# A change to a kernel

A Trainium2 kernel in Tile. Each change is traced through the code before it is run; then its result is given, and at the end why.

## The inputs

From the reference program:

~~~python
D_MODEL = 1024
BATCH = 1
SEQ = 512
DEPTH = 1
EPS = 1e-6
POOL_WINDOWS = (2, 4, 8, 16)
POOL_GROUPS = 4
POOL_WIDTH = D_MODEL // 2
POOL_GROUP_DIM = POOL_WIDTH // POOL_GROUPS
DN_HEADS = 8
DN_HEAD_DIM = 128
DN_WIDTH = DN_HEADS * DN_HEAD_DIM
CONV_WIDTH = 4
CHUNK = 64
PEER_HEADS = 8
N_KEYS = 128
N_EXPERTS = N_KEYS * N_KEYS
PEER_TOPK = 16
PEER_HALF = 128
PEER_QUERY_DIM = 2 * PEER_HALF
PEER_BLOCK = 64
SPLIT_POINTS = (
    POOL_WIDTH,
    POOL_WIDTH + 3 * DN_WIDTH,
    POOL_WIDTH + 4 * DN_WIDTH,
    POOL_WIDTH + 4 * DN_WIDTH + DN_HEADS,
    POOL_WIDTH + 4 * DN_WIDTH + 2 * DN_HEADS,
    POOL_WIDTH + 4 * DN_WIDTH + 2 * DN_HEADS + D_MODEL,
)
IN_COLS = POOL_WIDTH + 4 * DN_WIDTH + 2 * DN_HEADS + 2 * D_MODEL
HEAD_DIM = 64
NSA_HEADS = 8
NSA_KV_HEADS = 2
SWA_HEADS = 8
SWA_KV_HEADS = 2
CMP_BLOCK = 32
CMP_STRIDE = 16
CMP_HIDDEN = 256
SLC_BLOCK = 64
N_SELECT = 16
NSA_WINDOW = 512
SWA_WINDOW = 128
Q_BLOCK = 128
RMS_EPS = 1e-6
NEG = -1e30
def setup_inputs(seed=0):
    out = dict(first_inputs(seed))
    for name, value in second_inputs(seed + 1).items():
        if name != "x":
            out[name + "_2"] = value
    return out
def setup_inputs(seed=0):
    import zlib
    import numpy as np
    out = dict(_drawn_inputs(seed))
    spreads = {}
    factors = {'b_ada_2': 4.03, 'g_post_2': 2.67, 'pe_cmp_k_2': 64.0, 'pe_cmp_v_2': 8.0}
    for name, (base, spread) in spreads.items():
        noise = np.random.default_rng([zlib.crc32(name.encode()), seed]).standard_normal(out[name].shape)
        drawn = base * np.exp(spread * noise) if base else spread * noise
        out[name] = __import__('jax').numpy.asarray(drawn.astype(out[name].dtype))
    for name, factor in factors.items():
        out[name] = (out[name] * factor).astype(out[name].dtype)
    return out
~~~

## The kernel

This version passes the check below. Parts that the changes do not touch are left out, as marked.

~~~python
from contextlib import ExitStack
import numpy as np
import concourse.bass as bass
import concourse.tile as tile
from concourse import mybir
from concourse._compat import with_exitstack
F32 = mybir.dt.float32
F16 = mybir.dt.float16
BF16 = mybir.dt.bfloat16
I32 = mybir.dt.int32
U32 = mybir.dt.uint32
AF = mybir.ActivationFunctionType
ALU = mybir.AluOpType
AX = mybir.AxisListType
PSUM = bass.MemoryType.PSUM
DRAM = bass.MemoryType.DRAM
P = 128
S = 512
D = 1024
KD = 8
NH = 8
# ... lines 22 to 24 left out
PAIRS = [(a, b) for a in range(16) for b in range(16) if (a + 1) * (b + 1) <= 16]
GSC = 16384.0
NPAIR = len(PAIRS)
FIRST = [16, 24, 29, 33, 36, 38, 40, 42, 43, 44, 45, 46, 47, 48, 49, 1000]
PAIR_ROWS = [(0, 1, 16), (1, 1, 8), (2, 1, 5), (3, 1, 4), (4, 1, 3), (5, 3, 2), (8, 8, 1)]
PC = {}
# ... lines 31 to 51 left out
def shape_constants():
    p = np.arange(P)
    c1 = np.zeros((P, NC1), np.float32)
    def put(c, t, name, v):
        o, w = t[name]
        v = np.asarray(v, np.float32)
        c[: v.shape[0], o:o + w] = v.reshape(v.shape[0], w)
# ... lines 59 to 63 left out
    for l in range(7):
        b = 1 << l
        i, j = p[:, None] // b, p[None, :] // b
        lv.append((i % 2 == 1) & (j == i - 1))
# ... lines 68 to 83 left out
    put(c2, C2, "cmp_valid", (np.arange(4)[None] * 128 + p[:, None] >= 31))
    for name, v in (("slope", slopes), ("nslope", -slopes), ("islope", 1 / slopes)):
        put(c2, C2, name, np.broadcast_to(v[None], (P, 8)))
    put(c2, C2, "qs", 0.125 / slopes[np.arange(4)[None] + 4 * (p[:, None] // 64)])
    step = np.append(np.diff([0] + FIRST)[:15], 0)
    c3 = np.concatenate([np.repeat(v, 8) for v in (np.array(FIRST), step, np.arange(16))] + [np.repeat(np.arange(P), 2)])
# ... lines 90 to 98 stand in the diff
GS, GJ, GT = (0,) * 8 + (1, 1, 1, 1), 200, (0, 0)
K0 = 6.0
URGENT = {"d1": (0, 0), "d": (50, 50), "u": (50, 50)}
TK = (1.5, 1.1, 1.0, 0.8)
@with_exitstack
def tile_model(ctx: ExitStack, tc: tile.TileContext, A, out, dbg=None, stop=None):
# ... lines 105 to 109 left out
    V, G, T = nc.vector, nc.gpsimd, nc.tensor
    side = [V]
    act = nc.scalar.activation
    cp = ctx.enter_context(tc.tile_pool(name="consts", bufs=1))
    res = ctx.enter_context(tc.tile_pool(name="resid", bufs=1))
    xp = ctx.enter_context(tc.tile_pool(name="xparts", bufs=1))
    smp = ctx.enter_context(tc.tile_pool(name="small", bufs=2))
    wp = ctx.enter_context(tc.tile_pool(name="wstream", bufs=1))
    banks = {}
    def psum_pools(stack, **sizes):
        banks.clear()
        for name, bufs in sizes.items():
            banks[name] = stack.enter_context(tc.tile_pool(name="ps" + name, bufs=bufs, space=PSUM))
    ps1 = ExitStack()
    psum_pools(ps1, pm=3, pa=4, pt=1)
    drp = ctx.enter_context(tc.tile_pool(name="dram", bufs=1, space=DRAM))
    phase = ExitStack()
    pools = {}
    def slab(name, shape=(P, 512), dt=F32):
        if pools["s"] is None:
            return pools["x"].tile([P, D], F32, tag="ring", name=name, bufs=RING)[:, :512]
        return pools["s"].tile(list(shape), dt, tag="slab", name=name)
    def ptile(name, shape, dt=F32):
        return pools["p"].tile(list(shape), dt, tag="p", name=name)
    def pm(name="pm", shape=(P, 512)):
        return banks["pm"].tile(list(shape), F32, tag="pm", name=name)
    def pa(name="pa", shape=(P, 512)):
        return banks["pa"].tile(list(shape), F32, tag="pa", name=name)
    hT = res.tile([P, KD, S], F32, name="hT")
    for i in range(4):
        nc.sync.dma_start(hT[:, 2 * i:2 * i + 2, :], A["xT"][:, 2 * i:2 * i + 2, :])
    pc = cp.tile([P, NPC], F32, name="pc")
    nc.scalar.dma_start(pc, A["pc"])
    c1 = cp.tile([P, NC1], F32, name="c1")
    nc.sync.dma_start(c1, A["c1"])
    c3 = cp.tile([P, 5 * P], F16, name="c3")
# ... lines 146 to 165 left out
    def pow2(ss, n, nm):
        sb = ss.bitcast(BF16)
        q = "pt" if "pt" in banks else "pm"
        ps = banks[q].tile([P, 1], F32, tag=q, name="ps_ss")
        for u in range(n):
            T.matmul(ps, ones_b, sb[:, 2 * u + 1:2 * u + 2], start=(u == 0), stop=(u == n - 1))
        mi = smp.tile([P, 1], I32, tag="mi", name="mi", bufs=4)
        V.tensor_scalar(mi, ps.bitcast(I32), 1, 0x7F800000, op0=ALU.logical_shift_right, op1=ALU.bitwise_and)
        sc = smp.tile([P, 2], I32, tag="sc" + nm, name="sc" + nm, bufs=(6 if nm == "w" else 1))
        V.tensor_scalar(sc[:, 0:1], mi, -1.0, float(204 << 23), op0=ALU.mult, op1=ALU.add)
        side[0].tensor_scalar(sc[:, 1:2], mi, 1.0, float(50 << 23), op0=ALU.mult, op1=ALU.add)
        f = sc.bitcast(F32)
        return f[:, 0:1], f[:, 1:2]
    seq, place = [], {}
    def plan(key, src, n, kind, group=None, usplit=False):
        place[key] = len(seq)
        seq.append(dict(key=key, src=src, n=n, kind=kind, group=group or key, usplit=usplit))
    plan("ab", A["w_ab"], 320, "split")
    for u in range(26):
        plan(("in", u), A["w_in"][u], 2048, "split")
        if u >= 14:
            plan(("ada", u - 14), A["w_ada"][u - 14], 2048, "raw")
    for u in range(2):
        plan(("pool_up", u), A["w_pool_up"][u], 2048, "split", group="pool_up")
    for u in range(4):
        plan(("dn_up", u), A["w_dn_up"][u], 2048, "split")
# ... lines 192 to 231 stand in the diff
        plan(("in2", u), A["w_in2"][u], 2048, "split")
    for src in range(2):
        plan(("in2", 2 + src), A["w_in2"][2 + src], 2048, "split")
    for u in range(4, 15):
        plan(("in2", u), A["w_in2"][u], 2048, "split")
    for u in range(2):
        plan(("nsa", u), A["w_o_nsa"][u], 2048, "split")
    for u in range(15, 19):
        plan(("in2", u), A["w_in2"][u], 2048, "split")
    for u in range(2):
        plan(("swa", u), A["w_o_swa"][u], 2048, "split")
    for u in range(4):
        plan(("out", u), A["w_out"][u], 2048, "split")
    members = {}
    for e in seq:
        members.setdefault(e["group"], []).append(e)
    at = {"load": 0, "stat": 0, "split": 0}
    LOAD, STAT, SPLIT = 3, 3, 1
    gstat = {}
    rq = {"t": -K0, "in": 0, "out": 0}
    def advance(i, loads=False, split=0):
        while at["load"] <= min(i + LOAD, len(seq) - 1):
            e = seq[at["load"]]
            e["raw"] = wp.tile([P, 2048], F32, tag="raw", name="raw", bufs=4)
            nc.sync.dma_start(e["raw"][:, :e["n"]], e["src"])
            at["load"] += 1
        if loads:
            return
        def stat():
            e = seq[at["stat"]]
            at["stat"] += 1
            if e["kind"] == "raw":
                return
            m = members[e["group"]]
            j = m.index(e)
            if j == 0:
                gstat[e["group"]] = smp.tile([P, 4], F32, tag="ss", name="ss", bufs=4)
            junk = wp.tile([P, 2048], BF16, tag="junk", name="junk", bufs=1)
            ss = gstat[e["group"]]
            act(junk[:, :e["n"]], e["raw"][:, :e["n"]], AF.Square, accum_out=ss[:, j:j + 1])
            if j == len(m) - 1:
                s, inv = pow2(ss, len(m), "w")
                for x in m:
                    x["s"], x["inv"] = s, inv
        def split_unit():
            e = seq[at["split"]]
            if e["kind"] != "raw":
                n = e["n"]
# ... lines 280 to 286 stand in the diff
                e["sp"] = sp
            at["split"] += 1
        def ahead(k):
            key = seq[at[k]]["key"]
            name = "d1" if key[0] == "d" and (key[1] < R1 or key[1] // 2 in order[1:2]) else key[0]
            p = URGENT.get(name, (0, 0))[k == "split"]
            return tc.high_priority(p) if p else ExitStack()
        while at["stat"] <= min(i + STAT, len(seq) - 1):
            with ahead("stat"):
                stat()
        while at["split"] <= min(i + (split or SPLIT), len(seq) - 1):
            if seq[at["split"]]["kind"] != "raw" and "s" not in seq[at["split"]]:
                break
            with ahead("split"):
                split_unit()
    def need(key):
        i = place[key]
        advance(i)
        e = seq[i]
        assert e["kind"] == "raw" or "sp" in e, key
        return e
    def raw(key):
        e = need(key)
        return e["raw"][:, :e["n"]]
    def descale(e, isx, k=1.0):
        d = smp.tile([P, 1], F32, tag="dsc", name="dsc", bufs=6)
        side[0].tensor_scalar(d, e["inv"], isx, k, op0=ALU.mult, op1=ALU.mult)
        return d
    def mm3(ps, wh, wl, xh, xl, start, stop):
        T.matmul(ps, wh, xh, start=start, stop=False)
        T.matmul(ps, wh, xl, start=False, stop=False)
        T.matmul(ps, wl, xh, start=False, stop=stop)
    def proj3(ps, e, o, x):
        w = e["sp"].rearrange("p a (c k m) -> p a c k m", c=2, k=KD)
        for k in range(KD):
            mm3(ps, w[:, 0, o, k], w[:, 1, o, k], x[k][0], x[k][1], k == 0, k == KD - 1)
    def norm_add(nm, x, w=None, eng=V):
        n = x.shape[-1]
        sq = slab("sq")[:, :n]
        act(sq, x, AF.Square, scale=1.0 if w is None else w)
        if "acc" in nm:
            eng.tensor_tensor(nm["acc"], nm["acc"], sq, op=ALU.add)
        else:
            nm["acc"] = sq
    def norm_cols(nm):
        nt = nm["acc"].shape[-1] // P
        ps = pa("ps_n", (P, 4))
# ... lines 334 to 336 left out
    def rstd_cols(v):
        r = smp.tile([P, 4], F32, tag="rstd", name="rstd", bufs=6)[:, 0:v.shape[-1]]
        act(r, v, AF.Sqrt, bias=epsc, scale=1.0 / D)
        V.reciprocal(r, r)
        return r
    def cols_bcast(r):
        nt = r.shape[-1]
        ps = pa("ps_nb")
        for i in range(nt):
            T.matmul(ps[:, i * P:i * P + P], r[:, i:i + 1].to_broadcast([P, P]), ident, start=True, stop=True)
        return ps[:, 0:nt * P]
    def weight_bound(wcol, n, nm):
        jk = smp.tile([P, 16], F32, tag="wbj", name="wbj", bufs=1)
        ss = smp.tile([P, 4], F32, tag="wbs", name="wbs", bufs=1)
        V.scalar_tensor_tensor(jk[:, :n], wcol, 1.0, wcol, op0=ALU.mult, op1=ALU.mult, accum_out=ss[:, 0:1])
        return pow2(ss, 1, nm)
    def norm3_scale(wname, nm):
        w = pcol(wname)
        s, inv = weight_bound(w, 8, nm)
# ... lines 356 to 361 left out
    def norm3(nm, sl, ws, each=None, pool=False):
# ... lines 363 to 384 left out
    pools["s"] = phase.enter_context(tc.tile_pool(name="slab1", bufs=22))
    pools["q"] = phase.enter_context(tc.tile_pool(name="q8", bufs=6))
# ... lines 387 to 391 left out
    ws, isx, _ = norm3_scale("mix_norm_w", "m")
    norm3(nrm, slice(0, S), ws, pool=True)
# ... lines 394 to 396 left out
        ps = pm("ps_in")
# ... lines 398 to 405 left out
    ps = pm("ps_ab")
# ... lines 407 to 420 left out
    def delta_gen(half, q4, k4, v4_):
        h0 = half * 4
        st = None
        yield
        for n in range(NCH):
# ... lines 426 to 429 left out
            cb = lambda t: t[:, n, h0:h0 + 4, None].to_broadcast([P, 4, P])
# ... lines 431 to 435 left out
            for r in range(4):
                g1 = gcol[:, n, h0 + r:h0 + r + 1]
# ... lines 438 to 451 left out
            L = d2
# ... lines 453 to 477 left out
            for l in range(1, 7):
                lm = slab("lm")
                G.tensor_tensor(v4(lm), v4(L), lb(l), op=ALU.mult)
                px = pa("ps_x")
# ... lines 482 to 520 left out
            if n < NCH - 1:
# ... lines 522 to 524 left out
                s2 = slab("st")
# ... lines 526 to 531 left out
                st = s2
# ... lines 533 to 544 left out
        V.scalar_tensor_tensor(ab_[r8], xa_[r8], 0.0, ab_[r8], op0=ALU.max, op1=ALU.add)
# ... lines 546 to 564 left out
        V.tensor_tensor(becol, ecol_g, bcol, op=ALU.mult)
# ... lines 566 to 606 left out
    for _ in range(GJ):
# ... lines 608 to 611 left out
    nc.scalar.dma_start(crow, bass.AP(tensor=A["c"].tensor, offset=A["c"].offset, ap=[[0, P], [1, D]]))
# ... lines 613 to 621 left out
        ps, dsc = in_tile(24 + g)
        steps(1, GT[0])
        t = slab("xa")
        act(t, ps, AF.Copy, scale=dsc)
# ... lines 626 to 631 left out
    def pool_sum(g):
# ... lines 633 to 635 left out
        while sh < win_:
            s2 = slab("psum")
# ... lines 638 to 648 left out
        ps = pa("ps_pool")
        T.matmul(ps, pwt[:, g, :], pds[g], start=True, stop=True)
        o = pds[g]
        act(o, ps, AF.Copy, scale=pcol("pool_scale")[:, g:g + 1])
# ... lines 653 to 656 left out
        act(hi, v, AF.Copy, scale=s)
        V.scalar_tensor_tensor(lo, v, s, hi, op0=ALU.mult, op1=ALU.subtract)
    for h in range(NH):
        ps, dsc = in_tile(28 + h)
# ... lines 661 to 683 left out
        ps = pa("ps_rb")
# ... lines 685 to 689 left out
        G.tensor_tensor(z, z, o, op=ALU.mult)
# ... lines 691 to 694 left out
        ps, dsc = in_tile(36 + j)
# ... lines 696 to 701 left out
        act(t, ps, AF.Sigmoid, scale=dsc)
# ... lines 703 to 747 left out
        V.tensor_scalar(c[:, 1:2], e["inv"], inv, 2.0 ** 16, op0=ALU.mult, op1=ALU.mult)
# ... lines 749 to 751 left out
    for u in range(2):
# ... lines 753 to 756 left out
        for c in range(4):
# ... lines 758 to 760 left out
            dt_ = u * 4 + c
            V.scalar_tensor_tensor(gates[dt_], ps, dsc, gates[dt_], op0=ALU.mult, op1=ALU.mult)
    merged = []
    for u in range(4):
# ... lines 765 to 769 left out
        for c in range(2):
            dt_ = u * 2 + c
# ... lines 772 to 780 left out
    ws2, isx2, (s_w, inv_w) = norm3_scale("ffn_norm_w", "f")
    nrm = [{}, {}]
    dscs = {}
    def mix(u, c, sl):
        e = need(("mix", u))
        if u not in dscs:
            dscs[u] = descale(e, rg[:, 1:2])
        o = xs[u * 2 + c][:, sl]
        ps = pm("ps_mo")[:, :sl.stop - sl.start]
        proj3(ps, e, c, [(a[:, sl], b[:, sl]) for a, b in merged])
        V.scalar_tensor_tensor(o, ps, dscs[u], o, op0=ALU.mult, op1=ALU.add)
        for i, h in enumerate((HA, HB)):
# ... lines 793 to 797 left out
    for u in range(2):
        for c in range(2):
            mix(u, c, slice(0, S))
# ... lines 801 to 812 left out
    px = phase.enter_context(tc.tile_pool(name="px", bufs=1))
    pools["x"] = px
    side[0] = G
    stage1 = ExitStack()
    s1 = stage1.enter_context(tc.tile_pool(name="stage1", bufs=1))
    pools["s"] = stage1.enter_context(tc.tile_pool(name="slab2", bufs=14))
    keys = raw("keys").rearrange("p (j m) -> p j m", j=16)
    xrow = px.tile([P, D], F32, tag="row", name="xrow")
    for i in range(2):
        act(xrow[:, i * 512:i * 512 + 512], xps[i], AF.Copy, scale=isx2)
    xnd = [(a[:, P:], b[:, P:]) for a, b in xn]
    vi = s1.tile([P, 2048], F32, name="vi")
    val = vi[:, 0:1024].rearrange("p (t f h k) -> p t f h k", t=4, f=2, h=NH)
    idx = vi.bitcast(U32)[:, 1024:2048].rearrange("p (t f h k) -> p t f h k", t=4, f=2, h=NH)
    def top16(items):
        for v, w, bv, bi in items:
            V.max(bv[:, 0:8], v)
        for v, w, bv, bi in items:
            V.max_index(bi[:, 0:8], bv[:, 0:8], v)
        for v, w, bv, bi in items:
            V.match_replace(w, bv[:, 0:8], v, -3.0e38)
        for v, w, bv, bi in items:
            V.max(bv[:, 8:16], w)
        for v, w, bv, bi in items:
            V.max_index(bi[:, 8:16], bv[:, 8:16], w)
    wk = cp.tile([P, 2], F32, name="wk")
    V.tensor_scalar(wk[:, 0:1], s_w, 2.0 ** -37, None, op0=ALU.mult)
    V.tensor_scalar(wk[:, 1:2], inv_w, 2.0 ** 23, None, op0=ALU.mult)
# ... lines 841 to 886 stand in the diff
        if s < P:
            V.scalar_tensor_tensor(r, r, 1.0, xrow, op0=ALU.mult, op1=ALU.mult, accum_out=rowu[:, s:s + 1])
            if s == P - 1:
                act(rowu, rowu, AF.Gelu)
                V.tensor_tensor(rowg, rowg, rowu, op=ALU.mult)
            return
        s -= P
        g = rowg[:, s:s + 1]
        if not ysum:
            y = pools["2"].tile([P, D], F32, tag="ysum", name="ysum", bufs=1)
            V.tensor_scalar(y, r, g, None, op0=ALU.mult)
# ... lines 898 to 912 stand in the diff
    def rows_done():
        tick(1000)
        y = ysum[0]
        for i in range(2):
            ps = pa("ps_yt")
            for j in range(4):
# ... lines 919 to 988 stand in the diff
        nc.scalar.copy(i2T[:, sl], ps[:, 2 * P:3 * P])
        act(ghT[:, sl], ps[:, 0:P], AF.Copy, scale=GSC)
        V.scalar_tensor_tensor(glT[:, sl], ps[:, 0:P], GSC, ghT[:, sl], op0=ALU.mult, op1=ALU.subtract)
    def gate_chunk(ch):
        stg = [s1.tile([P, 64, 32], F32, tag="stg", name="stg", bufs=3) for _ in range(2)]
        for o8 in range(4):
            t0 = ch * 32 + o8 * 8
            B, Ah, Al = (slab(n_, (P, 4, P, 2), F16) for n_ in ("ohB", "ohA", "ohL"))
            im = iota_m[:, None].to_broadcast([P, 4, P, 2])
            col = lambda t: t[:, t0:t0 + 8].rearrange("p (q e) -> p q e", e=2)[:, :, None, :].to_broadcast([P, 4, P, 2])
            V.tensor_tensor(Ah, im, col(i1T), op=ALU.is_equal)
            V.tensor_tensor(B, im, col(i2T), op=ALU.is_equal)
            V.tensor_tensor(Al, Ah, col(glT), op=ALU.mult)
            A2 = slab("ohH", (P, 4, P, 2), F16)
# ... lines 1003 to 1016 left out
    for j in range(16):
        if j % 2 == 0:
            early(QD[j // 2])
        h, f = divmod(j, 2)
        e = need(("q", j // 2))
        if j < 2:
            if j == 0:
                qps = [pm("ps_q"), pm("ps_q")]
                for sl in (HA, HB):
                    for c in range(2):
                        proj3(qps[c][:, sl], e, c, [(a[:, sl], b[:, sl]) for a, b in xn])
            ps = qps[j]
        else:
            ps = pm("ps_q")
            proj3(ps, e, j % 2, xn)
        if "dsc" not in e:
            e["dsc"] = descale(e, isx2)
        qT = slab("pq")
        act(qT, ps, AF.Copy, scale=e["dsc"])
        ps = pa("ps_sc")
        for tt in range(4):
            T.matmul(ps[:, tt * P:(tt + 1) * P], qT[:, tt * P:(tt + 1) * P], keys[:, j, :], start=True, stop=True)
        sc, sc2 = slab("sc"), slab("sc2")
# ... lines 1040 to 1045 stand in the diff
        gelu[g] = t
    def load_gates(g, q=nc.sync):
        gt = pools["2"].tile([P, TD // 32, 4, 32], F32, tag="gt", name="gt", bufs=2)
        hf, o = divmod(g * 4, 64)
# ... lines 1050 to 1058 stand in the diff
            hi, lo = (v.rearrange("p i (c t) -> p c i t", t=32) for v in (ct[:, 0], ct[:, 1].bitcast(BF16)))
            V.scalar_tensor_tensor(t, gt, ca[:, 0:1], t, op0=ALU.mult, op1=ALU.mult)
# ... lines 1061 to 1083 stand in the diff
                norm_add(nm[2], x, pcol("final_norm_w")[:, dt_:dt_ + 1], eng=G)
            elif piece is None:
                tick(TK[1] if 2 * q >= R1 else TK[2])
    for op in PLAN.split():
        if op == "D":
# ... lines 1089 to 1124 stand in the diff
        t = smp.tile([P, 4], F32, tag="r1b", name="r1b", bufs=2)[:, :n // P]
        V.tensor_tensor(t, r1, r1, op=ALU.mult)
        V.tensor_tensor(t, t, pB, op=ALU.mult)
        r2 = rstd_cols(t)
        V.tensor_tensor(r2, r2, r1, op=ALU.mult)
        t = cols_bcast(r2)
        for k in range(KD):
            v = slab("nv")[:, :n]
            V.scalar_tensor_tensor(v, xs[k][:, sl], gss[:, k:k + 1], t, op0=ALU.mult, op1=ALU.mult)
            act(xn[k][0][:, sl], v, AF.Identity, bias=gss[:, 8 + k:9 + k])
            V.scalar_tensor_tensor(xn[k][1][:, sl], v, gss[:, 8 + k:9 + k], xn[k][0][:, sl],
                                   op0=ALU.add, op1=ALU.subtract)
        x2s.append((sl, r1))
    phase.close()
    side[0] = V
    if stop == "peer":
        return
    pools["s"] = phase.enter_context(tc.tile_pool(name="slab3", bufs=SL3))
    lp = phase.enter_context(tc.tile_pool(name="late", bufs=1))
    c2 = lp.tile([P, NC2], F32, name="c2")
    nc.scalar.dma_start(c2, A["c2"])
    def k2(name):
        o, w = C2[name]
        return c2[:, o:o + w]
    def p2(ct):
        e = need(("in2", ct // 2))
        if ct < 2:
            ps = p01[ct]
        else:
            ps = pm("ps_in2")
            proj3(ps, e, ct % 2, xn)
        if "dsc" not in e:
            e["dsc"] = descale(e, ish2)
        return ps, e["dsc"]
    def tproj(ct, nm, f=AF.Copy, k=None):
        ps, dsc = p2(ct)
        if k is not None:
            d = smp.tile([P, 1], F32, tag="dq", name="dq", bufs=2)
# ... lines 1163 to 1165 left out
        act(t, ps, f, scale=dsc)
        return t
    wn = [need(("nat", u)) for u in range(2)]
    ndsc = descale(wn[0], ish2)
    vnat, gnsa = [], []
    def first(sl):
        e = need(("in2", 0))
        for c in range(2):
            proj3(p01[c][:, sl], e, c, [(a[:, sl], b[:, sl]) for a, b in xn])
    for tt in range(4):
        ps = pm("ps_nat")
        for k in range(KD):
            w = wn[k // 4]["sp"][:, :, :4 * 408].rearrange("p a (k m) -> p a k m", k=4)[:, :, k % 4, :]
            sl = slice(tt * P, (tt + 1) * P)
# ... lines 1180 to 1182 left out
            T.matmul(ps[:, 0:408], xl, w[:, 0], start=False, stop=(k == KD - 1))
        t = slab("vnat")
        act(t[:, 0:384], ps[:, 0:384], AF.Copy, scale=ndsc)
        act(t[:, 384:408], ps[:, 384:408], AF.Sigmoid, scale=ndsc)
        vnat.append(t)
        if tt == 2:
            p01 = [pa("ps_in2") for _ in range(2)]
            first(slice(0, 384))
    first(slice(384, 512))
    w1s = {}
    for src in range(2):
        for u in range(2):
            for i in range(4):
                t = slab("cmpw")
                nc.sync.dma_start(t, A["w_cmp1"][src, u][:, i * 512:i * 512 + 512])
# ... lines 1198 to 1204 left out
    for src in range(2):
        ps, dsc = p2(src)
        pk = lp.tile([P, 2, S], F32, tag="pack", name="pack", bufs=2)
        for g in range(2):
            gs = slice(g * 64, g * 64 + 64)
# ... lines 1210 to 1218 left out
    psum_pools(ps2, pm=2, pa=3, pp=2, po=1)
# ... lines 1220 to 1252 left out
    def cmp_probs(qt):
        qsl = slice(qt * P, qt * P + P)
        pg = [pa("ps_c"), pa("ps_c")]
        for r in range(4):
            for g in range(2):
                gs = slice(g * 64, g * 64 + 64)
# ... lines 1259 to 1261 left out
        for g in range(2):
            g4 = lambda t: t.rearrange("p (r c) -> p r c", r=4)
            V.tensor_tensor(g4(s_[:, g * 124:g * 124 + 124]), g4(pg[g][:, 0:124]),
                            cmp_dist[:, qt, None, :].to_broadcast([P, 4, 31]), op=ALU.add)
        s3 = s_[:, 0:248].rearrange("p (h c) -> p h c", h=NH)
# ... lines 1267 to 1269 left out
        V.tensor_tensor(s3, s3, bc(mx), op=ALU.subtract)
# ... lines 1271 to 1277 left out
        V.tensor_tensor(s3, s3, bc(l_), op=ALU.mult)
# ... lines 1279 to 1294 left out
    def scores_a(j, qt):
        nk = (qt + 1) * P
# ... lines 1297 to 1320 left out
    def values_a(j, qt, po):
        nk = (qt + 1) * P
        mx, ss = state.pop((j, qt))
        nm = smp.tile([P, 2, 2], F32, tag="nma", name="nma", bufs=2)
        l_ = smp.tile([P, 2, 2], F32, tag="la", name="la", bufs=2)
        V.tensor_tensor(nm, mx, nsl[:, None, HP(j)].to_broadcast([P, 2, 2]), op=ALU.mult)
        for br in range(2):
            for e in range(2):
                act(ss[br, e][:, :nk], ss[br, e][:, :nk], AF.Exp, bias=nm[:, br, e:e + 1],
                    scale=2.0 ** -(j + 4 * e + 1), accum_out=l_[:, br, e:e + 1])
        V.reciprocal(l_, l_)
        gates_ = vnat[qt][:, 392:408].rearrange("p (b h) -> p b h", b=2)[:, :, HP(j)]
        V.tensor_tensor(l_, l_, gates_, op=ALU.mult)
# ... lines 1334 to 1355 left out
    def scores_b(j):
        mx = smp.tile([P, 4, 2], F32, tag="mxb", name="mxb", bufs=2)
        ss = {}
        for q2 in range(2):
            pss = [pa("ps_s"), pa("ps_s")]
            for qt in (q2 * 2, q2 * 2 + 1):
                kt0 = max(qt - 1, 0)
                nk = (qt + 1 - kt0) * P
# ... lines 1364 to 1367 left out
            for e in range(2):
                ss[q2, e] = s_ = slab("s")
                for qt in (q2 * 2, q2 * 2 + 1):
                    nk = P if qt == 0 else 256
                    c = qt % 2 * 256
                    V.tensor_tensor_reduce(out=s_[:, c:c + nk], in0=pss[e][:, c:c + nk], in1=k2("dist_swa")[:, -nk:],
                                           scale=1.0, scalar=-3.0e38, op0=ALU.add, op1=ALU.max,
                                           accum_out=mx[:, qt, e:e + 1])
        state[j, "b"] = (mx, ss)
    def values_b(j, po):
        mx, ss = state.pop((j, "b"))
        b4 = lambda t: t[:, None, HP(j)].to_broadcast([P, 4, 2])
        nm = smp.tile([P, 4, 2], F32, tag="nmb", name="nmb", bufs=2)
        l_ = smp.tile([P, 4, 2], F32, tag="lb", name="lb", bufs=2)
        es = smp.tile([P, 4, 2], F32, tag="esb", name="esb", bufs=2)
        V.tensor_tensor(mx, mx, b4(sinks), op=ALU.max)
        V.tensor_tensor(nm, mx, b4(nsl), op=ALU.mult)
        for qt in range(4):
            for e in range(2):
                nk = P if qt == 0 else 256
# ... lines 1388 to 1392 left out
        V.tensor_tensor(l_, l_, es, op=ALU.add)
        V.reciprocal(l_, l_)
        for q2 in range(2):
# ... lines 1396 to 1398 left out
            for e in range(2):
                for qt in (q2 * 2, q2 * 2 + 1):
                    nk = P if qt == 0 else 256
# ... lines 1402 to 1414 left out
        V.tensor_scalar(d, dsc, 0.5, None, op0=ALU.mult)
# ... lines 1416 to 1418 left out
        ps, dsc = p2(zc + 2 * j + ab)
        d = half(dsc)
        t = slab("zt")
        act(t, ps, AF.Tanh, scale=d)
        V.scalar_tensor_tensor(t, t, 1.0, ps, op0=ALU.add, op1=ALU.mult)
# ... lines 1424 to 1427 left out
        V.scalar_tensor_tensor(t, t, d, po, op0=ALU.mult, op1=ALU.mult)
# ... lines 1429 to 1432 left out
        ps, dsc = p2(21 + i)
        t = slab("mgate")
        act(t, ps, AF.Tanh, scale=half(dsc))
# ... lines 1436 to 1442 left out
    pos = {}
    for i, (j, x) in enumerate(units):
        if i + 1 < len(units):
            scores(units[i + 1])
        if x in (0, "b"):
            pos[j] = po = banks["po"].tile([P, 512], F32, tag="po", name="ps_o")
# ... lines 1449 to 1465 left out
    for i in range(2):
        s_, inv = pow2(o_ss[i], 4, f"o{i}")
# ... lines 1468 to 1479 left out
    for ab, nm in enumerate(("nsa", "swa")):
        for u in range(2):
# ... lines 1482 to 1492 left out
            for c in range(4):
# ... lines 1494 to 1496 left out
                dt_ = u * 4 + c
# ... lines 1498 to 1515 left out
        ps = pm("ps_out")[:, :sl.stop - sl.start]
# ... lines 1517 to 1543 left out
def layout(i):
    f = lambda a: np.asarray(a)
    L = {}
# ... lines 1547 to 1562 left out
    for nm in ("a_log", "dt_bias"):
        o, _ = PC[nm]
# ... lines 1565 to 1573 left out
    order = [part * 8 + half * 4 + r for half in range(2) for part in range(3) for r in range(4)]
# ... lines 1575 to 1582 left out
    L["w_query"] = _units(_tiles(f(i["peer_w_query"])[0]), 2)
# ... lines 1584 to 1588 left out
    up = f(i["peer_up"])[0].reshape(64, 2, P, D)
# ... lines 1590 to 1602 left out
    nat = np.concatenate([kvs[:, 128:], kvw[:, 128:], kvb[:, 128:], gn], 1)
# ... lines 1604 to 1626 left out
~~~

## The check

Each version is built for the chip and then run in the instruction-level simulator with its race detector on. The run must end, and the outputs must be finite and agree with the reference within bounds. A version can fail by a data race, a semaphore race, a deadlock, NaN or inf, wrong values, a read of memory that it has not written, or a refusal by the build. The simulator fills memory that was never written with NaN and refuses most reads of bytes that still belong to an earlier tile. Tile gives a tile its slot at its first write; tiles of one tag take their slots in the order in which the code first writes them, while other ready work may be reordered; a deadlock over slots is found when the kernel is built.

## Change 1, to the kernel above

~~~diff
--- before.py
+++ after.py
@@ -90,9 +90,10 @@
     return c1, c2, np.broadcast_to(c3[None], (P, c3.size)).astype(np.float16)
 R1 = 20
 TD = 384
-RING = 4
-GB = 3
-PLAN = "s0 D s1 D g0 D g1 D g2 D g3 D s2 D g4 D g5 D g6 D g7 D s3 g8 D g9 g10 D g11"
+RING = 5
+SPB = 2
+GB = 4
+PLAN = "D s1 D g0 D g1 D g2 D g3 D s2 D g4 D g5 D g6 D g7 D s3 g8 D g9 g10 D g11"
 QD = (0, 1, 1, 1, 1, 1, 1, 1)
 SL3 = 40
 DEC = 17
@@ -192,40 +193,47 @@
     for u in range(4):
         plan(("mix", u), A["w_mix_out"][u], 2048, "split")
     plan("keys", A["keys"], 2048, "raw")
-    nd = 0
-    for u in range(8):
-        for g in range(nd, nd + QD[u]):
-            for v in range(2):
-                plan(("d", g, v), A["down"][g * 2 + v], 2048, "split", group=("d", g))
-        nd += QD[u]
-        plan(("q", u), A["w_query"][u], 2048, "split")
     order, fresh = [], list(range(R1 // 2, 16))
     for i in range(R1 // 2):
         order.append(i)
         while fresh and len(order) * R1 < (i + 1) * 32:
             order.append(fresh.pop(0))
-    events = [("D", g) for g in range(R1)]
-    prep = lambda q: [("D" if g >= R1 else "L", g) for g in (2 * q, 2 * q + 1)]
-    pre = {i: prep(q) for i, q in enumerate(order)}
-    for i in range(16):
-        if i == 0:
-            events += pre[0] + [("C", order[0])] + [e for e in pre[1] if e[0] == "D"]
-            if pre[1][0][0] == "L":
-                events += pre[1]
+    early_ = lambda q: 2 * q < R1
+    halves_ = lambda q: [("D", g, u) for g in (2 * q, 2 * q + 1) for u in range(2)]
+    slots = [[[] for _ in range(4)] for _ in order]
+    last_ = 1
+    for i, q in enumerate(order):
+        if i > 1 and not early_(q):
+            free = [s for w in slots[max(last_ - 1, 0):i - 1] for s in w]
+            for j, x in enumerate(halves_(q)):
+                free[j * len(free) // 4].append(x)
+            last_ = i
+    stage2 = [("L", order[0])] + ([("L", order[1])] if early_(order[1]) else halves_(order[1])) + [("C", order[0])]
+    for i, q in enumerate(order):
         if i + 1 < 16:
-            events.append(("C", order[i + 1]))
-        if i + 2 < 16 and pre[i + 2][0][0] == "L":
-            events += pre[i + 2]
-        events.append(("U", order[i]))
-        if i + 2 < 16 and pre[i + 2][0][0] == "D":
-            events += pre[i + 2]
-    for e, g in events[nd:]:
-        if e == "D":
-            for u in range(2):
-                plan(("d", g, u), A["down"][g * 2 + u], 2048, "split", group=("d", g))
-        elif e == "U":
-            for u in range(4):
-                plan(("u", g, u), A["up"][g * 4 + u], 2048, "split", usplit=g != order[15] or u < 2)
+            stage2.append(("C", order[i + 1]))
+        if i + 2 < 16 and early_(order[i + 2]):
+            stage2.append(("L", order[i + 2]))
+        for u in range(4):
+            stage2 += [("U", q, u)] + slots[i][u]
+    def plan_down(g, u):
+        plan(("d", g, u), A["down"][g * 2 + u], 2048, "split")
+    nd = 0
+    for u in range(8):
+        for g in range(nd, nd + QD[u]):
+            plan_down(g, 0)
+            plan_down(g, 1)
+        nd += QD[u]
+        plan(("q", u), A["w_query"][u], 2048, "split")
+    for g in range(nd, R1):
+        plan_down(g, 0)
+        plan_down(g, 1)
+    for x in stage2:
+        if x[0] == "D":
+            plan_down(*x[1:])
+        elif x[0] == "U":
+            q, u = x[1:]
+            plan(("u", q, u), A["up"][q * 4 + u], 2048, "split", usplit=q != order[15] or u < 2)
     for u in range(2):
         plan(("nat", u), A["w_nat"][u], 4 * 408, "split", group="nat")
     for u in range(2):
@@ -280,7 +288,7 @@
                 if e["usplit"]:
                     sp = pools["2"].tile([P, 2, 2048], F16, tag="usp", name="usp", bufs=2)
                 else:
-                    sp = wp.tile([P, 2, 2048], F16, tag="sp", name="sp", bufs=3)
+                    sp = wp.tile([P, 2, 2048], F16, tag="sp", name="sp", bufs=SPB)
                 act(sp[:, 0, :n], e["raw"][:, :n], AF.Copy, scale=e["s"])
                 rq["lo"] = V.scalar_tensor_tensor(sp[:, 1, :n], e["raw"][:, :n], e["s"], sp[:, 0, :n],
                                                   op0=ALU.mult, op1=ALU.subtract)
@@ -841,46 +849,39 @@
     first_, step_, iota_ = (c3[:, i * P:(i + 1) * P].rearrange("p (a h) -> p a h", h=NH) for i in range(3))
     ged = drp.tile([R1, P, 4 * TD], F32, name="gedram")
     rowg = px.tile([P, P], F32, name="rowg")
-    rowi = px.tile([P, P], I32, name="rowi")
+    rowi = [px.tile([P, 64], I32, name="rowi") for _ in range(2)]
     rowu = px.tile([P, P], F32, name="rowu")
     iota_m = c3[:, 3 * P:].rearrange("p (m e) -> p m e", e=2)
     selT = s1.tile([P, 4, TD], F16, name="selT")
     i1T, i2T, ghT, glT = (selT[:, i] for i in range(4))
     gd = drp.tile([TD // 32, 2, P, 64, 32], F32, name="gdram")
-    rows_on = []
+    lim = [0]
     gelu, gts, cexp, csg, yds = {}, {}, {}, {}, {}
-    last = [0]
-    def expert_down(g):
-        if g < R1:
-            t = s1.tile([P, TD // 32, 4, 32], F32, tag="gelu", name="gelu", bufs=2)
-        else:
-            t = pools["2"].tile([P, TD // 32, 4, 32], F32, tag="gelu", name="gelu", bufs=GB)
-        gs = None
-        for i in range(4):
-            e = need(("d", g, i // 2))
-            last[0] = place["d", g, i // 2]
-            if gs is None:
-                gs = descale(e, isx2)
-                cs = smp.tile([P, 2], F32, tag="cs", name="cs", bufs=R1 + 4)
-                G.tensor_scalar(cs[:, 0:1], e["s"], wk[:, 0:1], None, op0=ALU.mult)
-                G.tensor_scalar(cs[:, 1:2], e["inv"], wk[:, 1:2], None, op0=ALU.mult)
-                csg[g] = cs
+    def expert_down(g, u):
+        if u == 0:
+            pool, n = (s1, 2) if g < R1 else (pools["2"], GB)
+            gelu[g] = pool.tile([P, TD // 32, 4, 32], F32, tag="gelu", name="gelu", bufs=n)
+        t, e = gelu[g], need(("d", g, u))
+        gs = descale(e, isx2)
+        if g // 2 not in csg:
+            csg[g // 2] = smp.tile([P, 2, 4], F32, tag="cs", name="cs", bufs=R1 // 2 + 3)
+        cs, j = csg[g // 2], g % 2 * 2 + u
+        G.tensor_scalar(cs[:, 0, j:j + 1], e["s"], wk[:, 0:1], None, op0=ALU.mult)
+        G.tensor_scalar(cs[:, 1, j:j + 1], e["inv"], wk[:, 1:2], None, op0=ALU.mult)
+        for c in range(2):
             ps = pm("ps_d")
-            proj3(ps[:, :TD], e, i % 2, xnd)
-            act(t[:, :, i], ps[:, :TD].rearrange("p (c t) -> p c t", t=32), AF.Gelu, scale=gs)
-            if rows_on:
-                tick(TK[0] if g >= R1 else TK[3], 2 * P if g >= R1 else P - 1)
-        if g < R1:
-            nc.scalar.dma_start(ged[g], t.rearrange("p c i t -> p (c i t)"))
-        else:
-            gelu[g] = t
-    LAG = 3
+            proj3(ps[:, :TD], e, c, xnd)
+            act(t[:, :, 2 * u + c], ps[:, :TD].rearrange("p (c t) -> p c t", t=32), AF.Gelu, scale=gs)
+            tick(TK[0] if g >= R1 else TK[3])
+        if g < R1 and u:
+            nc.scalar.dma_start(ged[g], gelu.pop(g).rearrange("p c i t -> p (c i t)"))
+    LAG = RING - 1
     rows_, ysum = {}, []
     def fetch(s):
         r = px.tile([P, D], F32, tag="ring", name="ring", bufs=RING)
         src = A["down_rows"] if s < P else A["up_rows"]
         G.indirect_dma_start(out=r, out_offset=None, in_=src,
-                             in_offset=bass.IndirectOffsetOnAxis(ap=rowi[:, s % P:s % P + 1], axis=0))
+                             in_offset=bass.IndirectOffsetOnAxis(ap=rowi[s % P // 64][:, s % 64:s % 64 + 1], axis=0))
         rows_[s] = r
     def row_step(s):
         r = rows_.pop(s)
@@ -898,15 +899,16 @@
             ysum.append(y)
         else:
             V.scalar_tensor_tensor(ysum[0], r, g, ysum[0], op0=ALU.mult, op1=ALU.add)
-    def tick(n, most=2 * P):
-        rq["t"] = min(rq["t"] + n, most)
-        while rq["in"] < LAG:
-            fetch(rq["in"])
-            rq["in"] += 1
-        while rq["out"] < min(int(rq["t"]), 2 * P):
-            while rq["in"] <= min(rq["out"] + LAG, 2 * P - 1):
+    def tick(n):
+        if not lim[0]:
+            return
+        rq["t"] = min(rq["t"] + n, lim[0])
+        while rq["out"] < int(rq["t"]) or rq["in"] < LAG:
+            while rq["in"] <= min(rq["out"] + LAG, lim[0] - 1):
                 fetch(rq["in"])
                 rq["in"] += 1
+            if rq["out"] >= int(rq["t"]):
+                break
             with tc.issue_after(rq["ins" if "ins" in rq else "lo"].ins):
                 row_step(rq["out"])
             rq["out"] += 1
@@ -919,70 +921,73 @@
                 T.transpose(ps[:, j * P:(j + 1) * P], y[:, (i * 4 + j) * P:(i * 4 + j + 1) * P], ident)
             o = hT[:, i * 4:i * 4 + 4, 0:P]
             V.tensor_tensor(o, o, ps.rearrange("p (j m) -> p j m", j=4), op=ALU.add)
-    ev = list(events)
+    done = [0]
     def early(n=1):
         for _ in range(n):
-            if ev[0] == ("D", R1 - 1) or ev[0][1] < R1 and ev[0][0] == "D":
-                expert_down(ev.pop(0)[1])
+            expert_down(done[0], 0)
+            expert_down(done[0], 1)
+            done[0] += 1
     def over_a(o, a, b, op):
-        V.tensor_tensor(o, a, b[:, :, None, :].to_broadcast([P, 16, 16, NH]), op=op)
+        V.tensor_tensor(o, a, b[:, :, None, :].to_broadcast([P, 16, 16, b.shape[-1]]), op=op)
     def sum_a(o, t):
         n = 8
         while n:
             d = t[:, 0:n] if n > 1 else o
             V.tensor_tensor(d if n > 1 else o[:, None], t[:, 0:n], t[:, n:2 * n], op=ALU.add)
             n //= 2
-    def select(tt):
-        ih = smp.tile([P, 2, 16, NH], F16, tag="ih", name="ih", bufs=1)
-        V.tensor_copy(ih, idx[:, tt].rearrange("p f h k -> p f k h"))
-        di = smp.tile([P, 16, NH], F16, tag="di", name="di", bufs=1)
+    def select(tt, h0=0, h1=NH):
+        nh, hs = h1 - h0, slice(h0, h1)
+        nk = nh * 16
+        ih = smp.tile([P, 2, 16, nh], F16, tag="ih", name="ih", bufs=1)
+        V.tensor_copy(ih, idx[:, tt, :, hs].rearrange("p f h k -> p f k h"))
+        di = smp.tile([P, 16, nh], F16, tag="di", name="di", bufs=1)
         V.memset(di[:, 15], 0.0)
         V.tensor_tensor(di[:, 0:15], ih[:, 0, 1:16], ih[:, 0, 0:15], op=ALU.subtract)
-        cand = slab("cand")[:, :NH * NPAIR].rearrange("p (h c) -> p h c", h=NH)
+        cand = slab("cand")[:, :nh * NPAIR].rearrange("p (h c) -> p h c", h=nh)
         o = 0
         for a0, na, nb in PAIR_ROWS:
             n = na * nb
-            shp = [P, NH, na, nb]
+            shp = [P, nh, na, nb]
             V.tensor_tensor(cand[:, :, o:o + n].rearrange("p h (a b) -> p h a b", a=na),
-                            val[:, tt, 0, :, a0:a0 + na, None].to_broadcast(shp),
-                            val[:, tt, 1, :, None, 0:nb].to_broadcast(shp), op=ALU.add)
+                            val[:, tt, 0, hs, a0:a0 + na, None].to_broadcast(shp),
+                            val[:, tt, 1, hs, None, 0:nb].to_broadcast(shp), op=ALU.add)
             o += n
         tp = slab("tp")
-        top = tp[:, 0:P].rearrange("p (h k) -> p h k", h=NH)
-        ex = tp[:, P:2 * P].rearrange("p (h k) -> p h k", h=NH)
-        pos = tp.bitcast(U32)[:, 3 * P:4 * P].rearrange("p (h k) -> p h k", h=NH)
-        c2_ = slab("cand2").rearrange("p (h c) -> p h c", h=NH)
-        top16([(cand[:, h, :], c2_[:, h, :NPAIR], top[:, h], pos[:, h]) for h in range(NH)])
-        p16, st, i1, i2 = (smp.tile([P, 16, NH], F16, tag=t, name=t, bufs=1) for t in ("p16", "st", "i1", "i2"))
+        top = tp[:, 0:nk].rearrange("p (h k) -> p h k", h=nh)
+        ex = tp[:, P:P + nk].rearrange("p (h k) -> p h k", h=nh)
+        pos = tp.bitcast(U32)[:, 3 * P:3 * P + nk].rearrange("p (h k) -> p h k", h=nh)
+        c2_ = slab("cand2")[:, :nh * 64].rearrange("p (h c) -> p h c", h=nh)
+        top16([(cand[:, h, :], c2_[:, h, :NPAIR], top[:, h], pos[:, h]) for h in range(nh)])
+        p16, st, i1, i2 = (smp.tile([P, 16, nh], F16, tag=t, name=t, bufs=1) for t in ("p16", "st", "i1", "i2"))
         ge, t1, t2 = (s1.tile([P, 64, 32], F32, tag="stg", name="stg", bufs=3).rearrange("p i t -> p (i t)")
-                      .bitcast(F16)[:, 0:2048].rearrange("p (a k h) -> p a k h", a=16, k=16) for _ in range(3))
-        each = lambda t: t[:, None].to_broadcast([P, 16, 16, NH])
+                      .bitcast(F16)[:, 0:256 * nh].rearrange("p (a k h) -> p a k h", a=16, k=16) for _ in range(3))
+        each = lambda t: t[:, None].to_broadcast([P, 16, 16, nh])
         V.tensor_copy(p16, pos.rearrange("p h k -> p k h"))
-        over_a(ge, each(p16), first_, ALU.is_ge)
-        over_a(t2, ge, step_, ALU.mult)
+        over_a(ge, each(p16), first_[:, :, 0:nh], ALU.is_ge)
+        over_a(t2, ge, step_[:, :, 0:nh], ALU.mult)
         over_a(t1, ge, di, ALU.mult)
         sum_a(st, t2)
         sum_a(i1, t1)
         V.tensor_tensor(st, p16, st, op=ALU.subtract)
-        V.tensor_tensor(i1, i1, ih[:, 0, 0:1].to_broadcast([P, 16, NH]), op=ALU.add)
-        over_a(ge, each(st), iota_, ALU.is_equal)
+        V.tensor_tensor(i1, i1, ih[:, 0, 0:1].to_broadcast([P, 16, nh]), op=ALU.add)
+        over_a(ge, each(st), iota_[:, :, 0:nh], ALU.is_equal)
         over_a(t2, ge, ih[:, 1], ALU.mult)
         sum_a(i2, t2)
-        V.tensor_tensor(ex, top, top[:, :, 0:1].to_broadcast([P, NH, 16]), op=ALU.subtract)
+        V.tensor_tensor(ex, top, top[:, :, 0:1].to_broadcast([P, nh, 16]), op=ALU.subtract)
         act(ex, ex, AF.Exp)
-        sm = smp.tile([P, NH, 1], F32, tag="sm", name="sm", bufs=1)
+        sm = smp.tile([P, nh, 1], F32, tag="sm", name="sm", bufs=1)
         V.tensor_reduce(sm, ex, AX.X, ALU.add)
         V.reciprocal(sm, sm)
-        w = rowg if tt == 0 else tp[:, P:2 * P]
-        V.tensor_tensor(w.rearrange("p (h k) -> p h k", h=NH), ex, sm.to_broadcast([P, NH, 16]), op=ALU.mult)
+        w = rowg[:, h0 * 16:h1 * 16] if tt == 0 else tp[:, P:2 * P]
+        V.tensor_tensor(w.rearrange("p (h k) -> p h k", h=nh), ex, sm.to_broadcast([P, nh, 16]), op=ALU.mult)
         if tt == 0:
             V.tensor_scalar(i1, i1, float(P), None, op0=ALU.mult)
-            V.tensor_tensor(rowi.rearrange("p (h k) -> p k h", h=NH), i1, i2, op=ALU.add)
+            V.tensor_tensor(rowi[h0 // 4].rearrange("p (h k) -> p k h", h=nh), i1, i2, op=ALU.add)
             return
         sl = slice((tt - 1) * P, tt * P)
         ps = pa("ps_tr")
         for i, v in enumerate((i1, i2)):
-            V.tensor_copy(tp[:, (2 + i) * P:(3 + i) * P].rearrange("p (h k) -> p k h", h=NH), v)
+            V.tensor_copy(tp[:, (2 + i) * P:(3 + i) * P].rearrange("p (h k) -> p k h", h=nh), v)
         for i in range(3):
             T.transpose(ps[:, i * P:(i + 1) * P], tp[:, (1 + i) * P:(2 + i) * P], ident)
         nc.scalar.copy(i1T[:, sl], ps[:, P:2 * P])
@@ -1040,6 +1045,9 @@
         nc.scalar.copy(sc, ps)
         top16([(sc[:, tt * P:(tt + 1) * P], sc2[:, tt * P:(tt + 1) * P], val[:, tt, f, h], idx[:, tt, f, h])
                for tt in range(4)])
+        if j % 8 == 7:
+            select(0, j // 8 * 4, j // 8 * 4 + 4)
+            lim[0] = 64 + j // 8 * 64
     def load_gelu(g):
         t = pools["2"].tile([P, TD // 32, 4, 32], F32, tag="gelu", name="gelu", bufs=GB)
         nc.sync.dma_start(t.rearrange("p c i t -> p (c i t)"), ged[g])
@@ -1050,9 +1058,11 @@
         q.dma_start(gt.rearrange("p c i t -> p c (i t)"), gd[:, hf, :, o:o + 4, :].rearrange("c p i t -> p c (i t)"))
         gts[g] = gt
     def combine(*gs):
-        ca, cb = (csg[g] for g in gs)
-        V.tensor_tensor(ca[:, 0:1], ca[:, 0:1], cb[:, 0:1], op=ALU.min)
-        V.tensor_tensor(ca[:, 1:2], ca[:, 1:2], cb[:, 1:2], op=ALU.max)
+        cs = csg[gs[0] // 2]
+        ca = smp.tile([P, 2], F32, tag="ca", name="ca", bufs=3)
+        V.tensor_reduce(ca[:, 0:1], cs[:, 0], AX.X, ALU.min)
+        V.tensor_reduce(ca[:, 1:2], cs[:, 1], AX.X, ALU.max)
+        csg[gs[0] // 2] = ca
         for g in gs:
             t, gt = gelu.pop(g), gts.pop(g)
             ct = pools["2"].tile([P, 2, 4, TD], F16, tag="cexp", name="cexp", bufs=4)
@@ -1061,23 +1071,23 @@
             nc.scalar.copy(hi, t)
             V.tensor_tensor(lo, t, hi, op=ALU.subtract)
             cexp[g] = ct
-    def expert_up(q, piece=None, nm=None):
+    def expert_up(q, u, piece=None, nm=None):
         sl = piece or slice(0, TD)
         n = sl.stop - sl.start
-        for dt_ in range(KD):
-            e = need(("u", q, dt_ // 2))
-            if (q, dt_ // 2) not in yds:
-                yds[q, dt_ // 2] = smp.tile([P, 1], F32, tag="yd", name="yd", bufs=5)
-                G.tensor_tensor(yds[q, dt_ // 2], e["inv"], csg[2 * q][:, 1:2], op=ALU.mult)
+        e = need(("u", q, u))
+        if (q, u) not in yds:
+            yds[q, u] = smp.tile([P, 1], F32, tag="yd", name="yd", bufs=5)
+            G.tensor_tensor(yds[q, u], e["inv"], csg[q][:, 1:2], op=ALU.mult)
+        w8 = e["sp"].rearrange("p a (i m) -> p a i m", i=8)
+        for dt_ in (2 * u, 2 * u + 1):
             ps = pm("ps_u") if piece and dt_ % 2 else pa("ps_u")
-            w8 = e["sp"].rearrange("p a (i m) -> p a i m", i=8)
             for i in range(8):
                 ct = cexp[2 * q + i // 4]
                 w = w8[:, :, i, dt_ % 2 * P:(dt_ % 2 + 1) * P]
                 ch, cl = ct[:, 0, i % 4, sl], ct[:, 1, i % 4, sl].bitcast(BF16)
                 mm3(ps[:, :n], w[:, 0], w[:, 1], ch, cl, i == 0, i == 7)
             o = xs[dt_][:, P + sl.start:P + sl.stop]
-            rq["ins"] = V.scalar_tensor_tensor(o, ps[:, :n], yds[q, dt_ // 2], o, op0=ALU.mult, op1=ALU.add)
+            rq["ins"] = V.scalar_tensor_tensor(o, ps[:, :n], yds[q, u], o, op0=ALU.mult, op1=ALU.add)
             if nm is not None:
                 x = xs[dt_][:, nm[0]]
                 norm_add(nm[1], x)
@@ -1089,36 +1099,35 @@
             early()
         elif op[0] == "s":
             select(int(op[1:]))
-            if op == "s0":
-                rows_on.append(1)
         else:
             gate_chunk(int(op[1:]))
-    while ev[0][0] == "D" and ev[0][1] < R1:
-        early()
+    early(R1 - done[0])
     stage1.close()
     pools["2"] = phase.enter_context(tc.tile_pool(name="stage2", bufs=1))
     pools["s"] = None
     nU, lg = 0, [g for q in order for g in (2 * q, 2 * q + 1)]
     for g in lg[:2]:
         load_gates(g, nc.scalar)
-    for e_, g in ev:
-        if e_ == "D":
-            expert_down(g)
-        elif e_ == "L":
-            load_gelu(g)
-        elif e_ == "C":
-            combine(2 * g, 2 * g + 1)
+    lim[0] = 2 * P
+    for x in stage2:
+        if x[0] == "D":
+            expert_down(*x[1:])
+        elif x[0] == "L":
+            load_gelu(2 * x[1])
+            load_gelu(2 * x[1] + 1)
+        elif x[0] == "C":
+            combine(2 * x[1], 2 * x[1] + 1)
             nU += 2
-            for x in lg[nU:nU + 2]:
-                load_gates(x)
-        elif e_ == "U":
-            if g != order[15]:
-                expert_up(g)
+            for g in lg[nU:nU + 2]:
+                load_gates(g)
+        elif x[1] != order[15]:
+            expert_up(*x[1:])
     rows_done()
     x2s = []
     for sl, pc_ in ((slice(0, 384), slice(0, 256)), (slice(384, 512), slice(256, 384))):
         nm = (sl, {}, {})
-        expert_up(order[15], pc_, nm)
+        for u in range(4):
+            expert_up(order[15], u, pc_, nm)
         n = sl.stop - sl.start
         pA, pB = norm_cols(nm[1]), norm_cols(nm[2])
         r1 = rstd_cols(pA)
~~~

### Trace

1. The diff, hunk by hunk.
 - Constants: `RING` 4→5, new `SPB = 2`, `GB` 3→4, `s0` leaves `PLAN`.
 - Plan: `stage2` replaces `events`; fresh down-halves are spread over up-units, and each half becomes its own scale group.
 - Split: tag `sp` goes from 3 to 2 slots.
 - Rows: `rowi` becomes two `[P, 64]` tiles; `expert_down(g, u)` works on a half; `cs` is `[P,2,4]` per pair; `LAG = RING - 1`; `fetch` picks `rowi[s % P // 64]`.
 - `tick` is bounded by `lim[0]`.
 - `select(tt, h0, h1)` handles part of the heads; `early` uses a counter.
 - Query loop: `select(0, …)` at j = 7 and 15, with `lim` 64 and then 128.
 - `combine` reduces into tag `ca`; `expert_up(q, u)` does one unit; the drive loops follow.

2. `order` by hand with R1 = 20: `fresh` is 10..15. The result is [0,10,1,11,2,3,12,4,5,13,6,14,7,8,15,9], 16 entries. Early count: `QD` sums to 7 and `PLAN` holds 13 `D`, so 20 = R1, and `early(R1 - done[0])` runs zero times. Weights are planned in the order they are consumed, since `seq` and the drive loop both walk `stage2`.

3. Can the `gelu` slots (4) run out in stage 2? The start is L0 (two tiles) and D20, D21 (two): four. C0 pops two and C10 pops two. L1 takes two; D22 falls in `slots[0]`, D23 in `slots[1]`, and C1 precedes D23. For q = 12, `free` is `slots[2:5]`, 12 places, taken at 0, 3, 6, 9; at i = 3 the live tiles are 24, two of pair 3, and 25, which is four after C2. That fits. C12 comes at i = 5, after the last half in `slots[4][1]`.

4. `cs` has 13 slots. Ten early pairs live until their `combine`, plus at most a few fresh ones. All four columns of each row are written by `j = g % 2 * 2 + u` before `V.tensor_reduce` reads them. `ca` has three slots; C(i+1) precedes U(i), so about two are live.

5. Does `SPB = 2` starve a consumer? The last pair's `usplit=q != order[15] or u < 2` puts u0, u1 in `usp` and u2, u3 in `sp`. Both pieces use them, and `nat` 0 is split ahead behind u2's release; the second piece does not read `nat`, so it proceeds. Then `wn` holds both `nat` units and `first(slice(0, 384))` at tt = 2 wants `in2` 0, a third `sp` tile, whose slot waits for `nat` 0's tt = 3 matmuls. Those come later in code but do not depend on `first` through any printed line, as they write `pm` while `p01` is `pa`; the scheduler may place ready work ahead. This is a risk, not a certain cycle.

6. `tick` arithmetic. At the first live tick `lim` = 64 and t is about -5, so `in < LAG` enters, and the inner loop fetches 0..4 into five ring slots, then breaks. At out = 1 fetch 5 takes the slot row 0 has left. At out = in = 64 the loop stops until `lim` = 128, then fetches 64..68. Row 127 reads `rowg`, both halves of which are written by j = 15. Ring counting closes.

7. `select` halves. j = 7 is h = 3, f = 1, so heads 0..3 of `val` and `idx` are written; j = 15 completes 4..7. With nh = 4, `rowi[h0 // 4]` viewed `(h k) -> p k h` is 64 columns, matching `s % 64`. `iota_[:, :, 0:nh]` and `first_` are repeated over heads, so the cut is sound. `cand2` is cut to nh*64. The values are right.

8. Now the slots of the two `rowi` tiles: `rowi = [px.tile([P, 64], I32, name="rowi") for _ in range(2)]`. The pool is `px = phase.enter_context(tc.tile_pool(name="px", bufs=1))`. No `tag` and no `bufs` is given. Here the untagged tiles take their name as tag, and tiles of one tag that give no `bufs` of their own share the pool's `bufs` slots. The neighbouring repeated allocations all state tags, with counts where more than one is needed: `tag="stg", … bufs=3`, `tag="ring", … bufs=RING`. So both `rowi` tiles have tag `rowi` and one slot.

9. Would that be harmless if the first were dead before the second is written? `rowi[0]` is first written by `select(0, 0, 4)` at j = 7 and takes the slot. `rowi[1]` is first written by `select(0, 4, 8)` at j = 15 and must wait until every accessor of `rowi[0]` is done. Those accessors are fetches 0..63 and, since `fetch` uses `s % P // 64`, also fetches 128..191, the `up_rows` gathers.

10. Can fetch 128 run before `rowi[1]` is written? Its `ring` tile comes after that of fetch 64 in one tag, and ring tiles are first written in code order. Fetch 64 reads `rowi[1][:, 0:1]`, so it follows the j = 15 write. With five ring slots fetch 128 also needs row steps up to 123 finished, which read gathers through `rowi[1]`. Hence write of `rowi[1]` → release of `rowi[0]` → fetch 191 → fetch 64 → write of `rowi[1]`. Reordering cannot break it, and the build finds it while allocating slots.

11. Remaining places. Space in stage 2: ring +4 KiB, `gelu` +6 KiB, `sp` -8 KiB, so about +2 KiB; the full total cannot be formed. The indirect gather stays on `G`, where the Trainium skill places indirect DMA. The new `V.tensor_reduce` reads a free-axis `[P, 4]` SBUF row, which that engine can reduce.

12. Ranking. The one-slot `rowi` cycle holds on every schedule and is met at build time, before any numeric result; the two-slot `sp` risk is only possible. The doubt left is whether a repeated name without a tag shares a slot, and the default tag rule says it does. The expected outcome is a deadlock over slots.

Verdict before the run: it deadlocks (chance of passing: 8 in 100).

### Result

The version deadlocked.

~~~text
DeadlockException: Deadlock detected!
Tile rowi_5483 (needed by I-7748, InstTensorTensor from kernel.py::985) is waiting for a slot of tag 'rowi' (without tag= or offset=, a tile's tag is its name) of pool 'px' (bufs=1); all of that tag's slots are held by rowi_5482.
Tile i1_7970 (needed by I-7986, InstTensorTensor from kernel.py::936) is waiting for a slot of tag 'i1' (without tag= or offset=, a tile's tag is its name) of pool 'small' (bufs=1); all of that tag's slots are held by i1_7716.
Tile i2_7971 (needed by I-7994, InstTensorTensor from kernel.py::936) is waiting for a slot of tag 'i2' (without tag= or offset=, a tile's tag is its name) of pool 'small' (bufs=1); all of that tag's slots are held by i2_7717.
Tile ih_9310 (needed by I-9311, InstTensorCopy from kernel.py::942) is waiting for a slot of tag 'ih' (without tag= or offset=, a tile's tag is its name) of pool 'small' (bufs=1); all of that tag's slots are held by ih_7913.
Tile di_10703 (needed by I-10704, InstMemset from kernel.py::944) is waiting for a slot of tag 'di' (without tag= or offset=, a tile's tag is its name) of pool 'small' (bufs=1); all of that tag's slots are held by di_9312.
Tile sp_11819 (needed by I-11820, InstActivation from kernel.py::292) is waiting for a slot of tag 'sp' (without tag= or offset=, a tile's tag is its name) of pool 'wstream' (bufs=2); all of that tag's slots are held by sp_11645, sp_11732.
Tile ps_d_11770 (needed by I-11771, InstMatmult from kernel.py::324) is waiting for a slot of tag 'pm' of pool 'pspm' (bufs=3); all of that tag's slots are held by ps_d_11653, ps_d_11684, ps_d_11739.
Tile raw_12013 (needed by I-12014, InstDMACopy from kernel.py::264) is waiting for a slot of tag 'raw' (without tag= or offset=, a tile's tag is its name) of pool 'wstream' (bufs=4); all of that tag's slots are held by raw_11633, raw_11720, raw_11807, raw_11893.
[cut]
~~~

## Trying a fix

Steps 8 to 10 already found this: I-7748 wants rowi_5483, while rowi_5482 holds the only slot of tag 'rowi' in 'px' (bufs=1). Both tiles stay live, so the tag must supply two slots. No other printed new list of tiles makes this slip.

~~~diff
--- before.py
+++ after.py
@@ -850,5 +850,5 @@
     ged = drp.tile([R1, P, 4 * TD], F32, name="gedram")
     rowg = px.tile([P, P], F32, name="rowg")
-    rowi = [px.tile([P, 64], I32, name="rowi") for _ in range(2)]
+    rowi = [px.tile([P, 64], I32, tag="rowi", name="rowi", bufs=2) for _ in range(2)]
     rowu = px.tile([P, P], F32, name="rowu")
     iota_m = c3[:, 3 * P:].rearrange("p (m e) -> p m e", e=2)
~~~

Two slots serve exactly two tiles, so the write by `select(0, 4, 8)` no longer waits for fetches 128 to 191. Two rows of 64 words take the 512 bytes of the old `[P, P]` tile. What may still show is a fault the deadlock hid: the two `sp` slots around `nat` and `in2` 0. That is possible rather than likely, since later ready work may overtake. Chance of passing: 82 in 100.

The patched version passed the check.

The run confirms two slots for `rowi`, and that the two `sp` slots and the stage 2 space, which the forecast left open, pass the check; the patched version was not run on a chip. The patch cures the fault, adds no order, and gives up no overlap and no part of the change. The rest of the change passed only together with this line.

## Why change 1 failed

The deciding rule is that a tile without a tag or `offset=` takes its name as tag, and without `bufs` it takes the pool's count; the message itself states the first half and shows the second. One slot can serve two tiles only if the first tile's last use does not depend on the second tile's first write, and here it does. The original kernel held all the row indices in one `[P, P]` tile, so no second slot was needed.

On a chip. The build stops while the instructions are being ordered, so no program exists and nothing reaches a chip.

The trace in hindsight. Steps 8 to 10 decided it. One claim of step 6 is false, though the verdict does not rest on it: the loop never stops at out = in = 64 to wait for `lim` = 128. Between j = 7 and j = 15 `early` runs four groups, which is 16 ticks of 0.8, so `rq["t"]` is only about 6.8 when `lim` becomes 128. Fetch 64 is then issued alone at out = 60, not in a batch 64..68. The first result settles step 12's doubt that a repeated name shares a slot. The patched version keeps `SPB = 2` and passes, so step 5's `sp` risk did not come about and the failing version's `sp` wait was no fault of its own. It also keeps `RING = 5` and `GB = 4`, so the total that step 11 could not form fits. Step 3 printed only the fresh pairs up to 12; the later ones also recount to at most four `gelu` tiles.

To carry over. Tiles of one pool made under one name and without a tag or `offset=`, in a comprehension or anywhere else, share that tag's slots. Where an earlier tile's last use depends on a later tile's first write, give each its own name or tag, or give the tag enough `bufs`.
